# A change to a kernel

A Trainium2 kernel in raw Bass. Each change is traced through the code before it is run; then its result is given, and at the end why.

## The inputs

From the reference program:

~~~python
D_MODEL = 1024
BATCH = 1
SEQ = 256
DEPTH = 2
N_MIXERS = 2
SB_HEADS = 16
SB_HEAD_DIM = D_MODEL // SB_HEADS
Q_BLOCK = 128
D_RNN = (D_MODEL * 5) // 4
LRU_BLOCKS = 10
LRU_BLOCK_W = D_RNN // LRU_BLOCKS
CONV_W = 4
LRU_C = 8.0
D_FF = ((8 * D_MODEL // 3 + 127) // 128) * 128
N_SUB = 3
MACARON_W = 0.5
EPS = 1e-6
N_SB_LAYERS = (DEPTH + 1) // 2
N_LRU_LAYERS = DEPTH // 2
DEPTH_2 = 4
CHUNK = 64
N_MIXERS_2 = 3
MLA_HEADS = 16
QK_NOPE = 64
QK_ROPE = 32
V_HEAD = 64
Q_LORA = 384
KV_LORA = 256
ROPE_THETA = 10000.0
CONV_WIDTH = 31
POOL_WINDOWS = (2, 4, 8, 16)
POOL_GROUPS = len(POOL_WINDOWS)
D_FF_2 = 4 * D_MODEL
NORM_EPS = 1e-6
NEG_INF = -1e30
_first_inputs = second_inputs
_narrow_inputs = second_inputs
_drawn_inputs = setup_inputs
def setup_inputs(seed=0):
    out = dict(first_inputs(seed))
    for name, value in second_inputs(seed + 1).items():
        if name != "x":
            out[name + "_2"] = value
    return out
def setup_inputs(seed=0):
    import zlib
    import numpy as np
    out = dict(_drawn_inputs(seed))
    spreads = {}
    factors = {'lru_b_r': 4.537}
    for name, (base, spread) in spreads.items():
        noise = np.random.default_rng([zlib.crc32(name.encode()), seed]).standard_normal(out[name].shape)
        drawn = base * np.exp(spread * noise) if base else spread * noise
        out[name] = __import__('jax').numpy.asarray(drawn.astype(out[name].dtype))
    for name, factor in factors.items():
        out[name] = (out[name] * factor).astype(out[name].dtype)
    return out
~~~

## The kernel

This version passes the check below. Parts that the changes do not touch are left out, as marked.

~~~python
from contextlib import ExitStack
import numpy as np
import concourse.bass as bass
from concourse import mybir
F32 = mybir.dt.float32
F32R = mybir.dt.float32r
I32 = mybir.dt.int32
ALU = mybir.AluOpType
ACT = mybir.ActivationFunctionType
AX_X = mybir.AxisListType.X
P = 128
D = 1024
S = 256
KD = D // P
F1 = 2816
F2 = 4096
DR = 1280
NB = DR // P
HEADS, DH = 16, 64
NOPE, ROPE, VH = 64, 32, 64
QL, KVL = 384, 256
# ... lines 22 to 28 left out
MODC = 3 * D
KINDS = ["ffn1", "sb", "ffn1", "ffn1", "lru", "ffn1", "mla", "ffn2", "conv", "ffn2", "pool", "ffn2", "mla", "ffn2"]
# ... lines 31 to 34 left out
MODW = MODC // 2
ARENA = 2 * F2 // P * S
FIRSTS = 7
UNITS = KD * MODC // MODW
# ... lines 39 to 44 left out
class Counts:
# ... lines 46 to 49 left out
    def add(self, what, by):
        self.n[what] = self.get(what) + by
# ... lines 52 to 63 left out
def build(nc, t, out, stop=None):
    ctx = ExitStack()
    def sb(name, shape, dt=F32):
        return ctx.enter_context(nc.sbuf_tensor(name, shape, dt))
    def sem(name):
        return ctx.enter_context(nc.semaphore(name))
    with ctx:
# ... lines 71 to 74 left out
        mod_acc = sb("mod_acc", [P, MODC])
# ... lines 76 to 82 left out
        one1 = sb("one1", [P, P])
        tri = sb("tri", [P, P])
        mone = sb("mone", [P, P])
# ... lines 86 to 92 stand in the diff
        share = sb("share", [P, len(WINDOWS), PADP])
# ... lines 94 to 98 left out
        mv = sb("mv", [P, 14, 24])
# ... lines 100 to 105 stand in the diff
               ("mla_kv_norm_g_2", 4), ("conv_b_pw1_2", 16), ("conv_w_dw_2", 8 * WIDTH), ("conv_b_dw_2", 8),
# ... lines 107 to 169 left out
            v[n] for n in ("qf", "kf", "mvt", "cn", "cn_hi", "cn_lo", "unseen", "unseen_r"))
# ... lines 171 to 176 stand in the diff
        def feature(j):
# ... lines 178 to 181 left out
        bk = ctx.enter_context(nc.psum_tensor("bk", [P, 8, 512], F32))
# ... lines 183 to 189 left out
        mod_used = sem("mod_used")
# ... lines 191 to 196 stand in the diff
        rms_ready = sem("rms_ready")
# ... lines 198 to 286 left out
        kinds = KINDS
# ... lines 288 to 298 stand in the diff
            stages = stages[:stop]
        LAST_GROUP = max([0] + [h for z in stages for h in z["groups"]])
        st_pool = [z for z in stages if z["kind"] == "pool"]
        NPIECE = 2 * (stages[-1]["c"] + CHUNKS[stages[-1]["kind"]])
        act_base = [KD * (z["n"] + sum(y["kind"] == "conv" for y in stages[:z["n"]])) for z in stages]
        POST = ("mla", "ffn2", "conv", "pool")
        def after(n):
            return "first" if n == 0 else "final" if n == 6 else "post" if kinds[n - 1] in POST else "plain"
# ... lines 307 to 311 left out
        for st in stages:
# ... lines 313 to 316 left out
        def split(p):
# ... lines 318 to 329 left out
            if c < 2:
                n, wide, at, cw = 2, KVL + ROPE, h * 2 * (KVL + ROPE), KVL + 2 * ROPE
                e = KVL
            else:
                n, wide, at, cw = (2 - h) * 4, NOPE + ROPE, h * 8 * (NOPE + ROPE), P
# ... lines 335 to 338 left out
            return [(lambda o: o3(o)[:, :, 0:wide], lambda r: r3(r)),
                    (lambda o: o3(o)[:, :, wide:wide + f], lambda r: r3(r)[:, :, e + f:e + ROPE]),
                    (lambda o: o3(o)[:, :, wide + f:wide + ROPE], lambda r: r3(r)[:, :, e:e + f])]
        def sq_pair(q):
            return (sig, ev)[q // 2][:, q % 2, :, :]
# ... lines 344 to 350 stand in the diff
            return tmp[:, n, :] if n < KD else sig[:, 0, n - KD, :]
        def mod_of(g):
            return (t["mod_w"][g // 3], g % 3 * MODC) if g < 6 else (t["ada_w_2"][(g - 6) // 2], (g - 6) % 2 * MODC)
        def mod_bias(g):
            return col("mod_b", 24 * g, 24) if g < 6 else col("ada_b_2", 24 * (g - 6), 24)
        def is_free(eng, w, i=0):
            eng.wait_ge(bank_free[w % 2], w // 2 + 1 + i)
# ... lines 358 to 361 left out
        def job_banks(w, n=4, width=S):
            return bk[:, 4 * (w % 2):4 * (w % 2) + n, 0:width]
# ... lines 364 to 371 left out
        def _(sp):
# ... lines 373 to 393 left out
            for u in range(UNITS):
                if u >= FIRSTS:
                    sp.wait_ge(mod_used, 2 + u - FIRSTS + 1)
# ... lines 397 to 464 left out
        def _(pool):
            k = Counts()
            def mod_half(g, r, h):
                w, at = mod_of(g)
                pool.wait_ge(mod_used, UNITS * g + 2 * r + h + 1)
                pool.dma_start(mod_raw[:, h, :].unsqueeze(1),
                               w.rearrange("(k p) m -> p k m", p=P)[:, bass.ds(r, 1),
                                   at + h * MODW:at + (h + 1) * MODW]).then_inc(mod_landed[h], 16)
            def mod_load(g, r):
                for h in range(2):
                    mod_half(g, r, h)
            def mod_unit(g, u):
                if u < UNITS:
                    mod_half(g, u // 2, u % 2)
                elif g < LAST_GROUP:
                    mod_half(g + 1, 0, u - UNITS)
            def mod_next(g, r):
                if r < KD:
# ... lines 483 to 498 stand in the diff
                                   hid_hi[:, tiles(pair, width), :].bitcast(F32), ALU.subtract).then_inc(hid_ready, 1)
            def gate_row(g):
                pool.wait_ge(mod_ready, g + 1)
# ... lines 502 to 507 left out
            pool.memset(ident[:, :], 0.0).then_inc(pool_step, 1)
# ... lines 509 to 531 left out
            for st in stages:
# ... lines 533 to 535 left out
                if st["kind"] == "ffn2":
                    g, n = st["groups"], st["hid"]
# ... lines 538 to 554 stand in the diff
                    pool.memset(unseen[:, 0:64], 1.0)
                    pool.memset(unseen[:, P + 64:2 * P], HIDE)
                    pool.memset(unseen[:, P + 320:P + 384], HIDE).then_inc(late_made, 1)
# ... lines 558 to 566 stand in the diff
                        for tap in range(WIDTH):
# ... lines 568 to 573 stand in the diff
                elif st["kind"] == "pool":
                    for buf in (ph, pa, pb):
# ... lines 576 to 581 left out
                    for q in range(4):
                        pool.wait_ge(pp_ready, q + 1)
                        pool.tensor_tensor(a_lo[:, 2 * q:2 * q + 2, :], pp[:, 2 * q:2 * q + 2, :],
# ... lines 585 to 602 stand in the diff
                    own_keys = sb_m[:, :].rearrange("p (b q) -> p b q", q=P)[:, 0:3:2, :]
                    pool.affine_select(out=own_keys, in_=own_keys, compare_op=ALU.is_gt, fill=HIDE, base=0,
# ... lines 605 to 615 stand in the diff
                            .then_inc(ix_ready, 1)
                    for n in range(NB):
# ... lines 618 to 623 left out
        def _(act):
# ... lines 625 to 645 left out
            def partly(i, o, bias=None):
                act.wait_ge(ss_ready, k.get("ss"))
                act.wait_ge(pre_ready, k.get("pre"))
                act.activation(st_[:, o:o + 1], st_[:, i:i + 1], ACT.Identity, scale=1.0 / D,
                               bias=eps_col[:, 0:1] if bias is None else st_[:, bias:bias + 1]).then_inc(pre_ready, 1)
                k.add("pre", 1)
            def tokens_inverse(i, o, bias=None):
# ... lines 653 to 655 left out
                act.activation(st_[:, 16 + n % 4:17 + n % 4], st_[:, i:i + 1], ACT.Ln, scale=1.0 / D,
                               bias=eps_col[:, 0:1] if bias is None else st_[:, bias:bias + 1]).then_inc(logs_ready, 1)
                act.wait_ge(logs_ready, n + 1)
                act.activation(st_[:, o:o + 1], st_[:, 16 + n % 4:17 + n % 4], ACT.Exp, scale=-0.5).then_inc(inv_ready, 1)
# ... lines 660 to 681 left out
                        tokens_inverse(3, 21, 10)
# ... lines 683 to 691 stand in the diff
                w = stages[g]["w"]
                made = 4 * sum(kd != "pool" for kd in kinds[:g])
                for j in range(KD):
# ... lines 695 to 699 left out
                    if kind == "pool":
                        act.wait_ge(xt_ready, KD * g + j // 2 * 2 + 2)
                        act.activation(ph[:, j, PADP:], turned_x(w, j), ACT.Identity, bias=shift, scale=gain).then_inc(h_ready, 1)
                    elif j % 4 < 2:
                        act.wait_ge(xt_ready, KD * g + j // 2 * 2 + 2)
                        act.activation(a_hi[:, j, :], turned_x(w, j), ACT.Identity, bias=shift, scale=gain).then_inc(ahi_ready, 1)
                        act.activation(feature(j), turned_x(w, j), ACT.Identity, bias=shift, scale=gain).then_inc(f_act, 1)
# ... lines 707 to 740 left out
            def heads_out(n, bank=4):
                if n >= 0 and n % 2 == 0 and n // 2 < HEADS // 2:
                    act.wait_ge(o_done, k.next("o") + 1)
                    act.activation(a_hi[:, n // 2, :], bk[:, bank + n // 2 % 2, 0:S], ACT.Copy).then_inc(ohi_ready, 1)
# ... lines 745 to 748 left out
            act.activation(lsp[:, 0, :], col("lru_lambda", 0, NB), ACT.Abs).then_inc(cact_ready, 1)
            act.wait_ge(cact_ready, 1)
            act.activation(lsp[:, 1, :], lsp[:, 0, :], ACT.Exp, scale=-1.0).then_inc(cact_ready, 1)
            pieces(0, 2)
            for st in stages:
# ... lines 754 to 768 left out
                act.wait_ge(mod_ready, g + 1)
# ... lines 770 to 792 left out
                elif st["kind"] == "mla":
# ... lines 794 to 835 left out
                    scale = (NOPE + ROPE) ** -0.5
# ... lines 837 to 839 left out
                    for m in range(HEADS // 2 + 4):
                        if m < HEADS // 2:
# ... lines 842 to 844 left out
                            for n in (2 * m, 2 * m + 1):
                                for a in range(2):
                                    s = slice(P * a, P + 2 * P * a)
                                    ins = act.activation(two(mp, m)[:, n % 2, s], bk[:, 2 * (m % 2) + n % 2, s], ACT.Exp,
                                                         bias=low[:, n, a:a + 1], scale=scale,
# ... lines 850 to 863 left out
                elif st["kind"] == "conv":
                    for b in range(4):
                        pieces(p + 4 + 4 * b, p + 8 + 4 * b)
                        is_done(act, c + 1 + 2 * b)
                        for e in range(2):
                            ins = act.activation(sig[:, b % 2, e, :], job_banks(w + b)[:, e, :], ACT.Sigmoid,
                                                 bias=col("conv_b_pw1_2", KD + 2 * b + e))
                        ins.then_inc(csig_ready, 1)
                    def diagonals(n):
                        if n - CONV_DVE >= DIAGS:
                            act.wait_ge(dw_done, n - CONV_DVE - DIAGS + 1)
                        for tap in range(WIDTH):
                            ins = act.activation(diag[:, (n - CONV_DVE) % DIAGS, tap, :], ident[:, :], ACT.Copy,
                                                 scale=col("conv_w_dw_2", KD * tap + n))
                        ins.then_inc(diag_act, 1)
                    def filtered(n):
                        act.wait_ge(dw_done, n - CONV_DVE + 1)
                        act.activation(cacc[:, n, :], job_banks(w + 4)[:, n - CONV_DVE, :], ACT.Identity,
                                       bias=col("conv_b_dw_2", n)).then_inc(conv_act, 1)
# ... lines 883 to 932 left out
                elif st["kind"] == "sb":
                    for b in range(4):
                        pieces(p + 4 + 4 * b, p + 8 + 4 * b)
                        is_done(act, c + 2 + 2 * b)
                        act.activation(qk[:, 4 * b:4 * b + 4, :], job_banks(w + b), ACT.Copy,
                                       scale=DH ** -0.5 if b < 2 else 1.0).then_inc(bank_free[(w + b) % 2], 1)
# ... lines 939 to 948 left out
                    for m in range(HEADS // 2 + 3):
                        if m < HEADS // 2:
# ... lines 951 to 957 left out
                            act.activation(two(sb_l, m), two(sb_l, m), ACT.Ln, bias=1.0).then_inc(l_ready, 1)
                        if 1 <= m <= HEADS // 2:
# ... lines 960 to 962 left out
                            act.activation(two(sb_w, m - 1), z_banks(m - 1), ACT.Exp).then_inc(e_ready, 1)
# ... lines 964 to 968 left out
                elif st["kind"] == "lru":
                    for b in range(5):
# ... lines 971 to 982 left out
                        for n in range(max(first - NB, 0), first + 4 - NB):
# ... lines 984 to 986 left out
                            act.activation(lxc[:, n, :], lxb[:, n, 0:S], ACT.Identity,
                                           bias=col("lru_conv_b", n), scale=col("lru_conv_w", n)).then_inc(xc_first, 1)
# ... lines 989 to 1006 left out
        def _(pe):
            k = Counts()
            pe.sem_inc(piece_used, OPS)
            def piece(p, i, ready, xs, kt, outs, first, last):
                pe.wait_ge(lo_ready, 2 * RAWS + p + 1 + 8 * i)
                n = 2
                for r in range(n):
                    if ready is not None:
                        pe.wait_ge(*ready(kt + r))
# ... lines 1016 to 1034 left out
            def by_token(w):
                def go(wh, wl, xh, xl, first, last):
                    for b in range(2):
                        o = job_banks(w, 2, 512)[:, b, :]
                        s = slice(P * b, P * b + P)
                        pe.matmul(o, xh[:, s], wh, start=first, stop=False)
                        pe.matmul(o, xh[:, s], wl, start=False, stop=False)
# ... lines 1042 to 1052 stand in the diff
                pe.wait_ge(lo_ready, 2 * RAWS + p + 1)
                for b, a, e in CUTS[2:]:
# ... lines 1055 to 1065 left out
            def keep_busy(bank, n):
                for _ in range(n):
                    pe.matmul(bank[:, 0:P], one1[:, :], one1[:, :], start=True, stop=True)
# ... lines 1069 to 1109 left out
            def gate_up(c, w, i, second=None, act_from=None):
                is_free(pe, w, i)
                for q in range(4):
                    p = 2 * c + q
                    pe.wait_ge(lo_ready, 2 * RAWS + p + 1 + 8 * i)
                    for r in range(4):
                        f = q % 2 * 4 + r
                        if act_from is not None and q == 0 and f == 0:
                            first_feature([(job_banks(w)[:, m, :], *(z[:, p % OPS, P * m:P * m + P] for z in (w_hi, w_lo)))
                                           for m in range(2)], act_from)
                            continue
                        if act_from is not None and q < 2:
                            pe.wait_ge(act_ready, act_from + f + 1)
                        for m in range(2):
                            o = job_banks(w)[:, q // 2 * 2 + m, :]
                            wh, wl = (z[:, p % OPS, 256 * r + P * m:256 * r + P * m + P] for z in (w_hi, w_lo))
                            pe.matmul(o, wh, a_hi[:, f, :], start=(f == 0), stop=False)
                            pe.matmul(o, wh, a_lo[:, f, :], start=False, stop=False)
                            ins = pe.matmul(o, wl, a_hi[:, f, :], start=False, stop=(f == KD - 1))
                    ins.then_inc(piece_used, 1)
                    if second is not None and q == 1:
                        second()
# ... lines 1132 to 1143 left out
            def head_out(h, v, wt, ready, bank=4):
                m, r = h // 2, slice(DH * (h % 2), DH * (h % 2) + DH)
                pe.wait_ge(*ready)
# ... lines 1147 to 1153 left out
                if h == HEADS - 1:
                    k.add("oact", HEADS // 2)
            def turn(w, blocks):
                is_free(pe, w)
                for j, b in enumerate(blocks):
                    r = b.shape[0]
# ... lines 1160 to 1175 stand in the diff
            pe.wait_ge(loaded, 16 * NLOADS)
            turn(0, [rows[0:min(P, NROW - P * j), j, :] for j in range(NPT)])
            turned()
# ... lines 1179 to 1182 left out
            pe.matmul(bk[:, 2, 0:S], one1[0:1, :], pos_f[:, :], start=True, stop=True).then_inc(rope_in, 1)
            mod_sum(0, 0)
            turned()
            pe.wait_ge(rope_read, 1)
            for st in stages:
# ... lines 1188 to 1198 stand in the diff
                act_in = lambda f: (act_ready, nq + f + 1)
                first_in = lambda f: act_in(f) if f else (ahi_ready, KD * k.get("ahi") + 1)
                if st["kind"] == "ffn2":
                    first_gate_up(c, w, nq, early(g))
                    turned()
                    gate_up(c + 2, w + 1, 0)
                    with pe.Fori(1, 4) as i:
# ... lines 1206 to 1212 stand in the diff
                    def by_columns(w, starts):
                        def go(p, r, f, xs, first, last):
                            wh, wl = (z[:, p % OPS, :] for z in (w_hi, w_lo))
                            xh, xl = (z(f) for z in xs)
# ... lines 1217 to 1292 left out
                    for m in range(HEADS // 2 + 3):
# ... lines 1294 to 1304 left out
                        if 2 <= m < HEADS // 2 + 2:
# ... lines 1306 to 1309 left out
                            for e in range(2):
                                for a in range(3):
                                    ins = pe.transpose(bk[:, 4 + e, P * a:P * a + P],
                                                       two(mp, h)[:, e, P * a:P * a + P], ident[:, :])
                            ins.then_inc(pt_done, 1)
                        if m >= 3:
                            h = m - 3
                            for e in range(2):
# ... lines 1318 to 1324 stand in the diff
                    gate_up(c + 2, w + 1, 0)
                    with pe.Fori(1, 2) as i:
                        for b in range(2):
                            gate_up(c + 2 * b, w + b, i)
# ... lines 1329 to 1341 left out
                    for n in range(CONV_DVE, KD):
# ... lines 1343 to 1350 left out
                        for tap in range(WIDTH):
                            ins = pe.matmul(job_banks(w + 4)[:, n - CONV_DVE, :], diag[:, (n - CONV_DVE) % DIAGS, tap, :],
                                            cu[:, n, tap:tap + S], start=(tap == 0), stop=(tap == WIDTH - 1))
                        ins.then_inc(dw_done, 1)
# ... lines 1355 to 1361 stand in the diff
                        if q % 2 == 0:
                            is_free(pe, w + q // 2)
# ... lines 1364 to 1375 left out
                elif st["kind"] == "ffn1":
                    first_gate_up(c, w, nq, early(g))
                    turned()
                    gate_up(c + 2, w + 1, 0)
                    with pe.Fori(1, 4) as i:
# ... lines 1381 to 1390 stand in the diff
                            job(c + 2 * b, w + b, i, A, 0, KD, first_in if i + b == 0 else None,
                                by_feature(w, nq) if i + b == 0 else None)
                            turned()
# ... lines 1394 to 1398 left out
                    for m in range(HEADS // 2 + 2):
# ... lines 1400 to 1419 left out
                        if m >= 2:
                            for e in range(2):
# ... lines 1422 to 1428 stand in the diff
                        turned()
# ... lines 1430 to 1432 left out
                    for n in range(NB):
# ... lines 1434 to 1436 left out
                        pe.matmul(bk[:, n % 8, 0:S], lw[:, n, :], lxc[:, n, :], start=True, stop=True)
                        pe.matmul(bk[:, n % 8, S:2 * S], lw[:, NB + n, :], lxc[:, n, :], start=True, stop=True)\
# ... lines 1439 to 1445 stand in the diff
            dve.sem_inc(lo_ready, 2 * RAWS)
            dve.sem_inc(mod_used, 2)
# ... lines 1448 to 1463 left out
            def mod_add(g, r, h):
# ... lines 1465 to 1469 left out
                else:
                    src = mod_raw[:, h, :]
                    dve.wait_ge(mod_landed[h], 16 * (UNITS // 2 * (g - 1) + r + 1))
# ... lines 1473 to 1478 stand in the diff
                                         in1=a, op0=ALU.mult, op1=ALU.add).then_inc(mod_used, 1)
            def turn_in(dst, w, n):
                dve.wait_ge(turn_done, k.next("turn") + 1)
                dve.tensor_copy(dst, job_flat(w, n)).then_inc(turn_read, 1)
            def mod_finish(g, w):
                dve.wait_ge(turn_done, k.next("turn") + 1)
                dve.tensor_tensor(mv[:, g, :], mod_out(w), mod_bias(g), ALU.add).then_inc(turn_read, 1)
                dve.wait_ge(turn_read, k.get("turn"))
                gain = col("norm_g", 8 * g, 8) if g < 6 else col("norm_g_2", 16 * (g - 6), 8)
                dve.scalar_tensor_tensor(out=mv_a[:, g, :], in0=mv[:, g, 8:16], scalar=1.0, in1=gain,
                                         op0=ALU.add, op1=ALU.mult)
                gate = mv[:, g, 16:24]
                if g >= 6:
                    ins = dve.tensor_tensor(mv_g[:, g, :], gate, col("norm_g_2", 16 * (g - 6) + 8, 8), ALU.mult)
                elif g % 3 == 1:
                    ins = dve.tensor_scalar(mv_g[:, g, :], gate, 1.0, None, ALU.add)
                else:
                    ins = dve.tensor_scalar(mv_g[:, g, :], gate, 1.0, 0.5, ALU.add, ALU.mult)
                ins.then_inc(mod_ready, 1)
            def inverse():
                s = k.get("rms") % 2
                dve.wait_ge(rms_ready, k.next("rms") + 1)
                return inv[:, s, :]
            def final_norm():
                dve.wait_ge(row_in, 16)
                for b in range(2):
                    dve.wait_ge(inv_ready, k.next("inv") + 1)
# ... lines 1506 to 1509 left out
            def tokens_normed(g):
                o = 20 if after(g) == "plain" else 22
                for b in range(2):
                    dve.wait_ge(inv_ready, k.next("inv") + 1)
                    for a, e in ((0, 512), (512, 1024)) if b == 0 else ((0, 256), (256, 512), (512, 1024)):
                        dve.tensor_scalar(xt[:, b, a:e], x[:, b, a:e], st_[:, o + b:o + b + 1], None, ALU.mult)\
                            .then_inc(xn_ready, 1)
# ... lines 1517 to 1524 stand in the diff
                    if j < KD and j % 4 >= 2 and kind != "pool":
                        dve.wait_ge(xt_ready, KD * g + j // 2 * 2 + 2)
                        dve.tensor_scalar(feature(j), turned_x(w, j), mv_a[:, g, j:j + 1], mv[:, g, j:j + 1],
                                          ALU.mult, ALU.add).then_inc(f_dve, 1)
# ... lines 1529 to 1541 left out
            def gated(g, w, i):
                b, a, e = CUTS[i]
                y = y_bank(w, b, a, e)
                if kinds[g] == "conv":
                    u = conv_y[:, b, a:e]
                    dve.tensor_tensor(u, y, conv_bias[:, a:e], ALU.add).then_inc(u_ready, 1)
                    dve.wait_ge(u_ready, k.next("u") + 1)
                    y = u
                if kinds[g] == "pool":
                    u = pool_y[:, b, a:e]
                    own_wait(own(dve.tensor_tensor(u, y, pool_bias[:, a:e], ALU.add)))
# ... lines 1553 to 1558 left out
            def added(g, i):
                b, a, e = CUTS[i]
                dve.wait_ge(t_ready, 4 * g + i + 1)
                dve.tensor_tensor(x[:, b, a:e], x[:, b, a:e], xt[:, b, a:e], ALU.add).then_inc(x_ready, 1)
            def first_half(g, w, c):
# ... lines 1564 to 1567 left out
                if kinds[g] not in POST:
# ... lines 1569 to 1574 stand in the diff
                    else:
                        is_done(dve, c)
                    gated(g, w, i)
                    if kinds[g] not in POST:
                        added(g, i)
            def post(g):
                for b in range(2):
                    dve.wait_ge(inv_ready, k.next("inv") + 1)
                    dve.wait_ge(t_ready, 4 * g + 4)
                    for h in range(2):
                        s = slice(512 * h, 512 * h + 512)
                        dve.scalar_tensor_tensor(out=x[:, b, s], in0=xt[:, b, s], scalar=st_[:, 20 + b:21 + b],
                                                 in1=x[:, b, s], op0=ALU.mult, op1=ALU.add).then_inc(x_ready, 1)
# ... lines 1588 to 1602 left out
            own_wait(own(dve.tensor_scalar(r, u, 2.0, None, ALU.add)))
# ... lines 1604 to 1606 left out
            own_wait(own(dve.tensor_scalar(s, r2, 1.0 / 17, 1.0 / 15, ALU.mult, ALU.add)))
            for d in (13, 11, 9, 7, 5, 3, 1):
                own_wait(own(dve.tensor_tensor(s, s, r2, ALU.mult)))
                own_wait(own(dve.tensor_scalar(s, s, 1.0 / d, None, ALU.add)))
            own_wait(own(dve.scalar_tensor_tensor(out=s, in0=s, scalar=2.0, in1=r, op0=ALU.mult, op1=ALU.mult)))
            own_wait(own(dve.tensor_scalar(r, col("lru_lambda", 0, NB), -1.0, 0.0, ALU.mult, ALU.max)))
            own_wait(own(dve.tensor_tensor(s, s, r, ALU.add)))
# ... lines 1614 to 1616 left out
            own_wait(own(dve.tensor_copy(rcol[:, :], bk[:, 0, 0:2])))
            ang, tr, red = rs[:, 0, :], rs[:, 1, :], rs[:, 2, :]
            dve.tensor_scalar(ang, bk[:, 2, 0:S], rcol[:, 0:1], None, ALU.mult).then_inc(rope_read, 1)
# ... lines 1620 to 1635 left out
            for st in stages:
# ... lines 1637 to 1833 left out
                elif st["kind"] == "ffn1":
# ... lines 1835 to 1841 left out
                    def two_jobs(i):
                        for b in range(2):
                            for h in range(2):
                                pieces(p + 4 + 4 * b + 2 * h, p + 6 + 4 * b + 2 * h, i)
                                mod_add(st["groups"][0], 2 * i + b, h)
                            product(w + b, c + 2 + 2 * b, b, n + 2 * i + b, i)
                    two_jobs(0)
                    with dve.Fori(1, 4) as i:
# ... lines 1850 to 1860 stand in the diff
                        for u in range(6 - m):
                            pieces(p + 48 + 12 * m + 2 * u, p + 50 + 12 * m + 2 * u)
                            if u < 6 - 2 * m:
                                v = 5 + 7 * m + u + (m == 0 and u > 2)
# ... lines 1865 to 1870 stand in the diff
                            first_half(g, w + 11, c + 28)
                elif st["kind"] == "sb":
# ... lines 1873 to 1876 left out
                    for m in range(HEADS // 2 + 3):
                        heads_out(2 * (m - 3), 6)
                        if m < HEADS // 2:
# ... lines 1880 to 1882 left out
                            dve.scalar_tensor_tensor(out=two(sb_s, m), in0=z_banks(m), scalar=0.0, in1=two(sb_l, m),
                                                     op0=ALU.max, op1=ALU.add).then_inc(sp_ready, 1)
# ... lines 1885 to 1891 left out
                elif st["kind"] == "lru":
# ... lines 1893 to 1911 left out
                    for n in range(NB):
                        own_wait(step[n])
                        dve.scalar_tensor_tensor(out=lri[:, n, 0, :], in0=lri[:, n, 0, :], scalar=1.0,
                                                 in1=lru_t(n), op0=ALU.add, op1=ALU.mult).then_inc(v_ready, 1)
# ... lines 1916 to 1952 left out
~~~

## The check

Each version is built for the chip and then run in the instruction-level simulator with its race detector on. The run must end, and the outputs must be finite and agree with the reference within bounds. A version can fail by a data race, a semaphore race, a deadlock, NaN or inf, wrong values, a read of memory that it has not written, or a refusal by the build. The simulator fills memory that was never written with NaN and refuses most reads of bytes that still belong to an earlier tile. The race detector takes semaphore waits and drains, with what follows from them, as order. Queue order serves between TensorE's matmuls and transposes, except in the row-tile case below; on another engine it does not order a compute instruction's write after an earlier compute instruction's read, whatever the distance. It also counts as data races, when nothing orders them, two engines on one PSUM bank and 32-partition quadrant, reads included; two matmuls from different row tiles of one tiling mode into one bank and quadrant; and two Pool instructions in which different Q7 cores both read or both write the same 16 partitions, the cores being counted from each operand's start partition. A wait on an engine's compute instruction covers its earlier compute instructions. Most reads of SBUF or PSUM bytes last written under another tensor's name are refused, padding included.

## Change 1, to the kernel above

~~~diff
--- before.py
+++ after.py
@@ -86,7 +86,7 @@
         ident = sb("ident", [P, P])
         eps_col = sb("eps_col", [P, 1])
         lsp = sb("lsp", [P, 6, NB])
-        rms = sb("rms", [P, 2, S])
+        rms = sb("rms", [P, 1, S])
         inv = sb("inv", [P, 2, S])
         rope = sb("rope", [P, S])
         rcol = sb("rcol", [P, 2])
@@ -100,6 +100,7 @@
         mv_a = sb("mv_a", [P, 14, KD])
         st_ = sb("st", [P, 32])
         mv_g = sb("mv_g", [P, 14, KD])
+        mod_row = sb("mod_row", [MODC // P, P])
         vec = [("mod_b", 2 * 72), ("norm_g", 48), ("c", 8),
                ("lru_conv_w", 40), ("lru_conv_b", 10), ("lru_b_r", 10), ("lru_b_i", 10), ("lru_lambda", 10),
                ("c_2", 8), ("ada_b_2", 4 * 48), ("norm_g_2", 4 * 4 * 8), ("mla_q_norm_g_2", 6),
@@ -171,6 +172,7 @@
         mp = place([("under_mp", [P, 2 * HEADS * S + 2 * D], F32), ("mp", [P, 6, 384], F32)])["mp"]
         mpt = tmp[:, 0:6, :].rearrange("p k s -> p (k s)").rearrange("p (n q) -> p n q", q=384)
         gate_rows = nc.dram_tensor("gate_rows", (len(KINDS), D), F32).ap()
+        folds = nc.dram_tensor("folds", (2, P, MODC), F32).ap()
         xt = tmp[:, :, :].rearrange("p (b k) s -> p b (k s)", b=2)
         gate = sig[:, :, :, :].rearrange("p a b s -> p (a b s)")
         spare = ev[:, :, :, :].rearrange("p a b s -> p (a b s)")
@@ -191,6 +193,7 @@
         turn_done = sem("turn_done")
         turn_read = sem("turn_read")
         mod_ready = sem("mod_ready")
+        fold_done = sem("fold_done")
         sq_ready = sem("sq_ready")
         log_ready = sem("log_ready")
         mean_done = sem("mean_done")
@@ -288,11 +291,14 @@
         CHUNKS = {"ffn1": 34, "sb": 16, "lru": 16, "mla": 14, "ffn2": 32, "conv": 12, "pool": 1}
         WJOBS = {"ffn1": 13, "sb": 8, "lru": 7, "mla": 12, "ffn2": 10, "conv": 7, "pool": 2}
         PAIRS = {"ffn1": 11, "ffn2": 16}
+        STEPS = 9
         GROUPS = {"ffn1": 2, "sb": 1, "mla": 1, "ffn2": 1}
         stages, c, w, hid, grp = [], 0, 0, 0, 1
         for n, kind in enumerate(kinds):
             groups = list(range(grp, min(grp + GROUPS.get(kind, 0), len(kinds))))
             late = stages[-1]["groups"][-1] if n and stages[-1]["groups"] else None
+            if "pool" in kinds[n - 1:n + 1] and n:
+                late = stages[9]["groups"][-1] if kind != "pool" else None
             stages.append(dict(kind=kind, n=n, c=c, w=w, hid=hid, groups=groups, late=late, nth=kinds[:n].count(kind)))
             c, w, hid, grp = c + CHUNKS[kind], w + WJOBS[kind], hid + PAIRS.get(kind, 0), grp + len(groups)
         if stop is not None:
@@ -344,7 +350,7 @@
         def sq_of(j):
             return sq_pair(j // 2)[:, j % 2, :]
         def mod_out(w):
-            return bk[:, 4 * (w % 2) + 1, S:S + MODC // P]
+            return bk[:, 4 * (w % 2) + 3, S:S + MODC // P]
         MEAN_CONV = 2 * sum(z["kind"] == "mla" for z in stages[:8]) + 1
         X_END = 4 * len(kinds) + 4
         def lru_t(n):
@@ -483,16 +489,23 @@
                     mod_load(g, r)
                 elif g < LAST_GROUP:
                     mod_load(g + 1, 0)
-            def mod_rest(g, beside=None):
-                with pool.Fori(0, 3) as i:
-                    for b in range(2):
-                        mod_load(g, 2 * i + b + 1)
-                        if beside is not None:
-                            beside(i, b)
-                for b in range(2):
-                    mod_next(g, 7 + b)
-                    if beside is not None:
-                        beside(3, b)
+            def fold(g, i):
+                if g is None:
+                    return
+                if i == 0:
+                    pool.wait_ge(mod_used, 2 + UNITS * (g + 1))
+                    pool.dma_start(folds[g % 2], mod_acc[:, :]).then_inc(fold_done, 16)
+                    return
+                pool.wait_ge(fold_done, 16 * (STEPS * (g - 1) + i))
+                if i == STEPS - 1:
+                    pool.wait_ge(mod_ready, g)
+                    pool.dma_start(mod_row[:, :], folds[g % 2, 0].rearrange("(j p) -> j p", p=P)).then_inc(fold_done, 16)
+                    return
+                n = P >> i
+                wide = min(MODW, n * MODC // 16)
+                flat = folds[g % 2].rearrange("k f -> (k f)")
+                upper, lower = (flat[a * MODC:(a + n) * MODC].rearrange("(q f) -> q f", f=wide) for a in (0, n))
+                pool.dma_start(upper, lower, accum_op=ALU.add, max_dma_last_dim=4 * MODW).then_inc(fold_done, 16)
             def hid_low(n, pair, slot, width=2):
                 pool.wait_ge(hhi_ready, n + 1)
                 pool.tensor_tensor(hid_lo[:, tiles(pair, width), :], ev[:, slot, :, :],
@@ -538,17 +551,19 @@
                     def two_low(i, b):
                         for e in range(2):
                             hid_low(n + 4 * i + 2 * b + e, 4 * i + 2 * b + e, e)
-                    with pool.Fori(0, 4) as i:
+                    for i in range(4):
                         for b in range(2):
                             two_low(i, b)
                             if g and b == 1:
                                 mod_load(g[0], i + 1)
+                            fold(st["late"], 2 * i + b + 1)
                     gate_tile(st["n"])
                     if g:
                         for r in range(5, KD):
                             mod_next(g[0], r)
                     if g:
                         mod_next(g[0], KD)
+                        fold(g[0], 0)
                 elif st["kind"] == "mla":
                     pool.memset(unseen[:, :], 0.0).then_inc(pool_step, 1)
                     pool.wait_ge(pool_step, k.next("pstep") + 3)
@@ -558,9 +573,12 @@
                     for r in range(1, KD + 1):
                         if st["groups"]:
                             mod_next(st["groups"][0], r)
+                        fold(st["late"], r)
                         if r == 5:
                             is_done(pool, st["c"] + 10)
                             gate_tile(st["n"])
+                    if st["groups"]:
+                        fold(st["groups"][0], 0)
                 elif st["kind"] == "conv":
                     pool.memset(cu[:, :, 0:WIDTH - 1], 0.0).then_inc(cu_zero, 1)
                     for n in range(CONV_DVE, CONV_ACT):
@@ -568,6 +586,8 @@
                             ins = pool.tensor_scalar(diag[:, (n - CONV_DVE) % DIAGS, tap, :], ident[:, :],
                                                      col("conv_w_dw_2", KD * tap + n), None, ALU.mult)
                         ins.then_inc(diag_ready, 1)
+                    for i in range(1, STEPS):
+                        fold(st["late"], i)
                     pool.wait_ge(ln_ready, 1)
                     gate_tile(st["n"])
                     pool.dma_start(conv_bias[:, :], whole_row(t["conv_b_pw2_2"])).then_inc(row_in, 16)
@@ -585,18 +605,28 @@
                                            a_hi[:, 2 * q:2 * q + 2, :].bitcast(F32), ALU.subtract).then_inc(act_ready, 2)
                 elif st["kind"] == "ffn1":
                     g, n = st["groups"][0], st["hid"]
-                    mod_rest(g, lambda i, b: hid_low(n + 2 * i + b, 2 * i + b, b))
+                    for j in range(KD):
+                        mod_next(g, j + 1)
+                        hid_low(n + j, j, j % 2)
+                        fold(st["late"], j + 1)
+                    fold(g, 0)
                     for b in range(3):
                         if b:
                             mod_next(g + 1, b)
                         hid_low(n + 8 + b, 8 + b, b % 2)
+                        fold(g, b + 1)
                     gate_tile(st["n"])
                     if st["n"] == 5:
                         pool.wait_ge(hid_ready, 2 + n + 11)
                         pool.dma_start(spare, whole_row(t["final_norm_g"])).then_inc(row_in, 16)
-                    for r in range(3, KD):
+                    for i in (4, 5, 6):
+                        fold(g, i)
+                    mod_next(g + 1, 3)
+                    for i in (7, 8):
+                        fold(g, i)
+                    for r in range(4, KD + 1):
                         mod_next(g + 1, r)
-                    mod_next(g + 1, KD)
+                    fold(g + 1, 0)
                 elif st["kind"] == "sb":
                     pool.memset(sb_m[:, :], 0.0).then_inc(pool_step, 1)
                     pool.wait_ge(pool_step, 3 + k.next("pstep"))
@@ -605,11 +635,15 @@
                                        pattern=[[0, 2], [1, P]], channel_multiplier=-1).then_inc(later_made, 1)
                     for r in range(1, KD + 1):
                         mod_next(st["groups"][0], r)
+                        fold(st["late"], r)
                         if r == 2:
                             is_done(pool, st["c"] + 2)
                             gate_tile(st["n"])
+                    fold(st["groups"][0], 0)
                 elif st["kind"] == "lru":
                     pool.memset(lxb[:, :, 0:TAPS - 1], 0.0).then_inc(xb_zero, 1)
+                    for i in range(1, STEPS):
+                        fold(st["late"], i)
                     for n in range(NB):
                         pool.wait_ge(ri_ready, n + 1)
                         pool.tensor_tensor(lri[:, n, 1, :], lri[:, n, 1, :], lxc[:, n, :], ALU.mult)\
@@ -683,9 +717,9 @@
             def inverse_root(bank, scale):
                 act.wait_ge(mean_done, k.next("mean") + 1)
                 n = k.next("root")
-                act.activation(rms[:, n % 2, :], bank, ACT.Ln, bias=eps_col[:, 0:1], scale=scale).then_inc(log_ready, 1)
+                act.activation(rms[:, 0, :], bank, ACT.Ln, bias=eps_col[:, 0:1], scale=scale).then_inc(log_ready, 1)
                 act.wait_ge(log_ready, n + 1)
-                act.activation(inv[:, n % 2, :], rms[:, n % 2, :], ACT.Exp, scale=-0.5).then_inc(rms_ready, 1)
+                act.activation(inv[:, n % 2, :], rms[:, 0, :], ACT.Exp, scale=-0.5).then_inc(rms_ready, 1)
             def root(w, scale=1.0):
                 inverse_root(job_flat(w, S), scale)
             def a_high(g, kind, p):
@@ -1042,11 +1076,13 @@
                         ins = pe.matmul(o, xl[:, s], wh, start=False, stop=last)
                     return ins
                 return go
-            def job(c, w, i, xs, kt0, kts, ready, outs=None, tail=None):
+            def job(c, w, i, xs, kt0, kts, ready, outs=None, tail=None, beside=None):
                 is_free(pe, w, i)
                 n = (kts + 1) // 2
                 for q in range(n if tail is None else n - 1):
                     piece(2 * c + q, i, ready, xs, kt0 + 2 * q, outs or by_feature(w), q == 0, q == n - 1)
+                    if beside is not None and q == n // 2:
+                        mod_sum(beside, w - 1)
                 if tail is not None:
                     last_piece(2 * c + n - 1, w, xs, kt0 + 2 * n - 2)
             def last_piece(p, w, xs, kt):
@@ -1160,16 +1196,18 @@
                     ins = pe.transpose(job_flat(w, 2048)[:, P * j:P * j + r], b, ident[0:r, 0:r])
                 ins.then_inc(turn_done, 1)
                 k.add("turn", 1)
-            def mod_sum(g, w, a=0, b=MODC // P):
-                if a == 0:
-                    is_free(pe, w)
-                    pe.wait_ge(mod_used, 2 + UNITS * (g + 1))
-                for j in range(a, b):
-                    ins = pe.matmul(mod_out(w)[:, j:j + 1], mod_acc[:, P * j:P * j + P], one1[:, 0:1],
-                                    start=True, stop=True)
-                if b == MODC // P:
-                    ins.then_inc(turn_done, 1)
-                    k.add("turn", 1)
+            def mod_sum(g, w):
+                is_free(pe, w)
+                if g == 0:
+                    pe.wait_ge(mod_used, 2 + UNITS)
+                    for j in range(MODC // P):
+                        ins = pe.matmul(mod_out(w)[:, j:j + 1], mod_acc[:, P * j:P * j + P], one1[:, 0:1],
+                                        start=True, stop=True)
+                else:
+                    pe.wait_ge(fold_done, 16 * STEPS * g)
+                    ins = pe.transpose(mod_out(w), mod_row[:, :], ident[0:MODC // P, 0:MODC // P])
+                ins.then_inc(turn_done, 1)
+                k.add("turn", 1)
             def turned():
                 pe.wait_ge(turn_read, k.get("turn"))
             pe.wait_ge(consts, 1)
@@ -1188,11 +1226,9 @@
                 c, w, g = st["c"], st["w"], st["n"]
                 A = (y_hi, y_lo)
                 H = (lambda f: hid_hi[:, f, :], lambda f: hid_lo[:, f, :])
-                if st["late"]:
-                    mod_sum(st["late"], w)
-                elif g:
+                if g:
                     is_free(pe, w)
-                    keep_busy(job_banks(w)[:, 3, :], 16 if after(g) == "post" else 6)
+                    keep_busy(job_banks(w)[:, 3, :], 16 if after(g) == "post" else 8)
                 turn_x(w)
                 turned()
                 nq = act_base[g]
@@ -1206,7 +1242,7 @@
                         for b in range(2):
                             gate_up(c + 2 * b, w + b, i)
                     job(c + 16, w + 8, 0, H, 0, F2 // P, lambda f: (hid_ready, 2 + st["hid"] + f // 2 + 1), by_token(w + 8))
-                    job(c + 24, w + 9, 0, H, 0, F2 // P, None, by_token(w + 9), tail=True)
+                    job(c + 24, w + 9, 0, H, 0, F2 // P, None, by_token(w + 9), tail=True, beside=st["late"])
                 elif st["kind"] == "mla":
                     C = (lambda f: cn_hi[:, f, :], lambda f: cn_lo[:, f, :])
                     nc_ = 3 * st["nth"]
@@ -1318,7 +1354,7 @@
                                 head_out(2 * h + e, mvt, mpt[:, 2 * (h % 2) + e, :], (pt_ready, m0 + h + 1), 6)
                     pe.wait_ge(oact_ready, k.get("oact"))
                     job(c + 10, w + 10, 0, A, 0, KD, None, by_token(w + 10))
-                    job(c + 12, w + 11, 0, A, 0, KD, None, by_token(w + 11), tail=True)
+                    job(c + 12, w + 11, 0, A, 0, KD, None, by_token(w + 11), tail=True, beside=st["late"])
                 elif st["kind"] == "conv":
                     first_gate_up(c, w, nq, early(g))
                     turned()
@@ -1355,7 +1391,7 @@
                     part_mean((2, 3, 6, 7))
                     y_mean(w + 6)
                     job(c + 8, w + 5, 0, A, 0, KD, lambda f: (act_ready, nq + KD + f + 1), by_token(w + 5))
-                    job(c + 10, w + 6, 0, A, 0, KD, None, by_token(w + 6), tail=True)
+                    job(c + 10, w + 6, 0, A, 0, KD, None, by_token(w + 6), tail=True, beside=st["late"])
                 elif st["kind"] == "pool":
                     pe.wait_ge(lo_ready, 2 * RAWS + 2 * c + 2)
                     for q in range(4):
@@ -1381,10 +1417,10 @@
                         for b in range(2):
                             gate_up(c + 2 * b, w + b, i)
                     for b in range(8, 11):
-                        gate_up(c + 2 * b, w + b, 0, second=(lambda: mod_sum(st["groups"][0], w + 9)) if b == 8 else None)
+                        gate_up(c + 2 * b, w + b, 0, second=(lambda: mod_sum(st["late"], w + 10)) if b == 9 and st["late"] else None)
                         turned()
                     job(c + 22, w + 11, 0, H, 0, 22, lambda f: (hid_ready, 2 + st["hid"] + f // 2 + 1), by_token(w + 11))
-                    job(c + 28, w + 12, 0, H, 0, 22, None, by_token(w + 12), tail=True)
+                    job(c + 28, w + 12, 0, H, 0, 22, None, by_token(w + 12), tail=True, beside=st["groups"][0])
                 elif st["kind"] == "sb":
                     for i in range(2):
                         for b in range(2):
@@ -1422,7 +1458,7 @@
                                 head_out(2 * (m - 2) + e, vt, two(sb_w, m - 2)[:, e, :], (e_ready, m - 1), 6)
                     pe.wait_ge(oact_ready, HEADS // 2)
                     job(c + 12, w + 6, 0, A, 0, KD, None, by_token(w + 6))
-                    job(c + 14, w + 7, 0, A, 0, KD, None, by_token(w + 7), tail=True)
+                    job(c + 14, w + 7, 0, A, 0, KD, None, by_token(w + 7), tail=True, beside=st["late"])
                 elif st["kind"] == "lru":
                     for b in range(5):
                         job(c + 2 * b, w + b, 0, A, 0, KD, first_in if b == 0 else None, by_feature(w, nq) if b == 0 else None)
@@ -1439,7 +1475,7 @@
                             .then_inc(ri_done, 1)
                     pe.wait_ge(ri_ready, NB)
                     job(c + 10, w + 5, 0, A, 0, NB, lambda f: (lact_ready, f + 1), by_token(w + 5))
-                    job(c + 13, w + 6, 0, A, 0, NB, None, by_token(w + 6), tail=True)
+                    job(c + 13, w + 6, 0, A, 0, NB, None, by_token(w + 6), tail=True, beside=st["late"])
         @block.vector
         def _(dve):
             k = Counts()
@@ -1473,6 +1509,8 @@
                 dve.wait_ge(mod_used, UNITS * g + 2 * r + h + 1)
                 a = mod_acc[:, h * MODW:(h + 1) * MODW]
                 if isinstance(r, int) and r == 0:
+                    if g >= 2:
+                        dve.wait_ge(fold_done, 16 * (STEPS * (g - 2) + 1))
                     dve.tensor_scalar(a, src, cc[:, 0:1], None, ALU.mult).then_inc(mod_used, 1)
                     return
                 dve.scalar_tensor_tensor(out=a, in0=src, scalar=cc[:, bass.ds(r, 1)],
@@ -1517,8 +1555,6 @@
             def a_values(g, kind, p):
                 w = stages[g]["w"]
                 tokens_normed(g)
-                if stages[g]["late"]:
-                    mod_finish(stages[g]["late"], w)
                 dve.wait_ge(mod_ready, g + 1)
                 made = 4 * sum(kd != "pool" for kd in kinds[:g])
                 for j in range(KD + 1):
@@ -1569,6 +1605,8 @@
                     for i in range(2):
                         added(g, i)
             def second_half(g, w, c):
+                if stages[g]["late"] and kinds[g] != "ffn1":
+                    mod_finish(stages[g]["late"], w - 1)
                 for i in (2, 3):
                     if i == 2:
                         dve.wait_ge(tail_done, tail_base[g] + 1)
@@ -1850,11 +1888,11 @@
                         two_jobs(i)
                     for b in range(8, 11):
                         pieces(p + 4 * b + 4, p + 4 * b + 6)
-                        if b == 8:
-                            mod_finish(st["groups"][0], w + 9)
-                        else:
+                        if b > 8:
                             mod_add(st["groups"][1], b - 9, 1)
                         pieces(p + 4 * b + 6, p + 4 * b + 8)
+                        if b == 9 and st["late"]:
+                            mod_finish(st["late"], w + 10)
                         mod_add(st["groups"][1], b - 8, 0)
                         product(w + b, c + 2 * b + 2, b % 2, n + b)
                     for m in range(2):
@@ -1865,6 +1903,8 @@
                                 mod_add(st["groups"][1], v // 2, v % 2)
                             if m == 0 and u == 2:
                                 mod_add(st["groups"][1], 4, 0)
+                        if m:
+                            mod_finish(st["groups"][0], w + 11)
                         if m:
                             second_half(g, w + 12, c + 34)
                         else:
~~~

### Trace

1. The hunks, in order.
- `rms` shrinks to one slot.
- `mod_row` [24, 128] (SBUF), `folds` (2, 128, 3072) (DRAM) and the semaphore `fold_done` are new.
- `STEPS = 9`; `late` is changed around the pool stage.
- `mod_out` moves from bank 1 to bank 3 of a group, columns 256 to 279.
- Pool: `mod_rest` goes; `fold(g, i)` is placed in every stage kind except pool.
- ACT: `inverse_root` uses `rms[:, 0, :]`.
- PE: `job` gets `beside`, which calls `mod_sum(beside, w - 1)`. `mod_sum` becomes a transpose of `mod_row` for g above 0. The stage head always runs `keep_busy` when `g` is nonzero.
- DVE: `mod_add` waits on `fold_done`; `mod_finish` moves to `second_half`, to the ffn1 loop at b == 9, and to m == 1.

2. Fold shapes. MODC = 3072 and MODW = 1536. Step 1 has n = 64, wide 1536, 128 rows. Step 5 has n = 4, wide 768, 16 rows. Step 7 has n = 1, wide 192, 16 rows. `upper` covers rows 0 to n-1 and `lower` rows n to 2n-1, which are disjoint. The seven halvings leave the sum in row 0. The accumulate is issued from Pool, which the Trainium skill's DMA page requires. Steps 0 to 8 make nine increments of 16, matching `STEPS`. Each step from 1 to 8 waits for its predecessor's full count, so an accumulate never overlaps the one before it. The arithmetic holds.

3. Transpose operand. `mod_row` is 24 x 128 and the identity 24 x 24, giving 128 x 24 into `mod_out`. Element [p, j] is feature 128j + p, the layout that the old matmul columns had. `mod_row` is written by step 8 under its own name before PE reads it. Its overwrite is guarded by `pool.wait_ge(mod_ready, g)`, because group g-1 must have been finished. This closes.

4. `late` table. Groups are stage 0 [1,2], 1 [3], 2 [4,5], 3 [6,7], 5 [8,9], 6 [10], 7 [11], 9 [12], 11 [13]. `late` is 2 at stage 1, 3 at 2, 5 at 3, 7 at 4, None at 5, 9 at 6, 10 at 7, 11 at 8, None at 9 and 10, 12 at 11, 13 at 12. Each group is finished before its own stage: 12 in stage 11, 13 in stage 12. For a possible deadlock, stage 3 is the tight one. Pool's fold(6, 8) needs `mod_ready` 6, which comes from `mod_finish(5)` at b == 9. By then Pool has run all `hid_low` calls and `mod_next(g + 1, 3)`, so DVE is fed. No cycle appears.

5. `rms` with one slot. The Exp reads `rms`, and the next Ln overwrites it on the same engine. Before that Ln, `act.wait_ge(mean_done, ...)` depends on later PE work. Whether that follows from `rms_ready` lies in omitted lines, so it stays unresolved and small.

6. `fold_done` with two DMAs in flight. In stage 1, r = 8: `mod_next(3, 8)` loads group 4, and its h = 1 half waits `mod_used` for 16*4 + 2 = 66. Then fold(2, 8) issues the `mod_row` DMA. Then fold(3, 0) waits `2 + UNITS * (g + 1)` = 66, which is already met, and issues at once. Both raise `fold_done`. PE waits `16 * STEPS * g` = 288 for group 2, which step 8 should complete. Nothing makes step 0 of group 3 wait for step 8 of group 2. The DMA page warns that two DMAs in flight on one semaphore can fill a wait with the wrong completions. This is a real suspicion of a semaphore race. It would be masked only if the two increments were taken as arriving in queue order, which the same page denies.

7. Bank of `mod_out` within the last job. In stage 0 the jobs are w+11 = 11 and w+12 = 12. `beside` calls `mod_sum(1, 11)`, so it writes group 1, bank 4 + 3 = 7. Job 11 used banks 4 and 5 by `by_token`. DVE's `gated` reads for job 11 therefore touch other banks than 7. Inside the job there is no collision.

8. The next writer of bank 7. Stage 1 starts with w = 13. The printed head is `is_free(pe, w)` followed by `keep_busy(job_banks(w)[:, 3, :], ...)`. 13 % 2 = 1, so this is bank 7 again, columns 0 to 127, all partitions. Question: does anything order DVE's read in `mod_finish(1, 11)` before these matmuls?
- `is_free(13)` waits `bank_free[1]` for 13//2 + 1 = 7, which is the release of job 11.
- Job 11 is consumed by `first_half(g, w + 11, c + 28)` at m == 0. The `mod_finish(st["groups"][0], w + 11)` call stands later, at m == 1, just before `second_half`. A release tied to the first half therefore does not cover the later read. The exact increment line is left out, but its data is read in the first half.
- `turn_read`, which the `mod_finish` read raises, is waited for on PE only in `turned()`. `turned()` stands after `turn_x(w)`, below `keep_busy`. After the `beside` call in `job` there is no `turned()`.
- The remaining pieces of job 12 need `lo_ready`. DVE makes those pieces in the u loop before `mod_finish`, so that wait does not cover the read either.
Nothing printed orders the two.

9. Other stages. sb puts its sum in `mod_sum(late, w + 6)`, and the next stage begins at w + 8 with the same parity. ffn2 uses w + 8 with the next at w + 10; mla uses w + 10 with the next at w + 12. Each time, `mod_finish(late, w - 1)` opens `second_half`, after the first half's release, and the next `keep_busy` hits the same bank 3. The disjoint columns (256 to 279 against 0 to 127) do not help: the PSUM page of the Trainium skill counts any two engines in one bank and quadrant as a collision, whatever the columns.

10. The ffn1 sum at b == 9 is different. `mod_sum(late, w + 10)` is followed by `turned()` after that `gate_up`, so the DVE read completes before the b == 10 job touches group w + 10. That place closes.

11. Weighing. The PSUM bank pair in step 8 occurs at the first stage boundary and recurs at most later ones, with no printed wait between VectorE's read and TensorE's write. Step 6 gives a second fault, on `fold_done`, first clearly met in stage 1. The forecast is a data race on bank 7 between `mod_finish` and `keep_busy`, with the semaphore race as the next most likely report.

Verdict before the run: it fails with a data race (chance of passing: 13 in 100).

### Result

The version failed with a data race.

~~~text
PsumBankConflict: PSUM bank conflict (core 0): DVE READ(bk) and the earlier PE WRITE(bk) both use PSUM bank 7, partitions 0-31, and nothing orders them: the earlier instruction is PE instruction #1378 and engine DVE is only synchronized with PE instructions through #1360.
Prior Instruction I-6906 :  PE Matmult out=[dt.float32@bk_set+3584:[[4096, 128], [1, 128]]] in=[dt.float32@one1_set:[[128, 128], [1, 128]], dt.float32@one1_set:[[128, 128], [1, 128]]] start_tensor_calc=True stop_tensor_calc=True tile_size=(128, 128) tile_position=(0, 0) 
Current Instruction I-18217 : DVE TensorTensor wait:S[turn_done]>=3 out=[dt.float32@mv_set+24:[[336, 128], [1, 24]]] in=[dt.float32@bk_set+3840:[[4096, 128], [1, 24]], dt.float32@cols_set+24:[[1024, 128], [1, 24]]] op=AluOpType.add  update:S[turn_read]++1
~~~

## Trying a fix

Step 8: `turn_done` 3 is group 1's sum (`mv` offset 24, bank 7), whereas PE #1378, past DVE's #1360, belongs to stage 1's `keep_busy`. `turned()` must precede it. Steps 6 and 5 leave `fold_done` step 0 and the single `rms` slot unchained; both get waits.

~~~diff
--- before.py
+++ after.py
@@ -495,4 +495,5 @@
                 if i == 0:
                     pool.wait_ge(mod_used, 2 + UNITS * (g + 1))
+                    pool.wait_ge(fold_done, 16 * STEPS * (g - 1))
                     pool.dma_start(folds[g % 2], mod_acc[:, :]).then_inc(fold_done, 16)
                     return
@@ -718,4 +719,5 @@
                 act.wait_ge(mean_done, k.next("mean") + 1)
                 n = k.next("root")
+                act.wait_ge(rms_ready, n)
                 act.activation(rms[:, 0, :], bank, ACT.Ln, bias=eps_col[:, 0:1], scale=scale).then_inc(log_ready, 1)
                 act.wait_ge(log_ready, n + 1)
@@ -1229,4 +1231,5 @@
                 if g:
                     is_free(pe, w)
+                    turned()
                     keep_busy(job_banks(w)[:, 3, :], 16 if after(g) == "post" else 8)
                 turn_x(w)
~~~

`turned()` waits for every sum's read before any stage's `keep_busy`; DVE reaches `mod_finish` without work from the next stage on PE. All nine steps of group g - 1 are issued before `fold(g, 0)`, so its new wait ends and chains every `fold_done` increment. The `rms_ready` wait counts earlier Exps only. The risk is another hidden hazard in the moved sums or the DRAM accumulates, more than a deadlock. Chance of passing: 66 in 100.

The patched version passed the check.

The run confirms the patched version as a whole (it was not run on a chip), but no hunk alone. The third hunk cures the reported race, so that `keep_busy` can no longer overlap the sum's read, and the first hunk chains `fold_done`. The try states the single `rms` slot as "unchained", but step 5 left that unresolved: the `rms_ready` wait guesses at left-out lines, and no run shows a need for it. That DVE reaches `mod_finish` "without work from the next stage" on PE also rests partly on left-out lines.

## Why change 1 failed

The deciding rule is the checker's, on bank and quadrant. The PSUM page of the Trainium skill agrees: a TensorE write overlapping a VectorE read there raises `PSUM_COLLISION` and mostly returns wrong data. A chip's results can be wrong when the two overlap. Before the change a `turned()` followed the sum in the ffn1 loop, and `keep_busy` ran only in the `elif` without a late sum.

The trace in hindsight. The forecast before the run was right, and step 8 decided it. Step 9's places rest on the same missing wait, and the `turned()` at the stage head covers them too.

The second fault, step 6, also stood in the failing version: `fold(2, 8)` and `fold(3, 0)` could both be raising `fold_done` while PE waited for 288. An increment that a wait did not count must be ordered after the wait or after the increments that it counted, and this one was ordered after neither by any printed line. The run stopped on the bank conflict, so that race was not reported. The patched version makes step 0 wait for `16 * STEPS * (g - 1)`, which is 288 for group 3.

Step 5 was left open on omitted lines. The patched version adds its own `rms_ready` wait, so its pass does not tell whether the order was there already. Steps 8 and 9 rested partly on the unprinted `bank_free` increment; the message confirms for step 8 that this increment did not cover the read.

To carry over. When a PSUM result moves to a bank that another matmul reuses, and its consumer moves later, check that the next TensorE writer of that bank and quadrant is ordered after the consumer's read, even if the columns are disjoint. When DMAs share one counting semaphore, check for each wait that every increment which it does not count is ordered after the wait or after the increments which it counts; making each new DMA wait for the last one's full count is one way to get that.
